# A change to a kernel

A Trainium2 kernel in raw Bass. Each change is traced through the code before it is run; then its result is given, and at the end why.

## The inputs

From the reference program:

~~~python
D_MODEL = 1024
BATCH = 1
SEQ = 256
DEPTH = 2
GRID_W = 64
CTX_LEN = 256
MIX_WIDTH = D_MODEL
A_WIDTH = MIX_WIDTH // 2
B_WIDTH = MIX_WIDTH - A_WIDTH
SHORT_CONV_W = 3
CONFORMER_CONV_W = 31
AB_IN = 3 * A_WIDTH + 2 * B_WIDTH
C_HEAD_DIM = 64
C_V_DIM = 2 * C_HEAD_DIM
C_HEADS = (MIX_WIDTH // 2) // C_V_DIM
C_QK = C_HEADS * 2 * C_HEAD_DIM
C_V = C_HEADS * C_V_DIM
HY_WIDTH = MIX_WIDTH - C_V
CD_IN = 2 * C_QK + C_V + 3 * HY_WIDTH
Q_BLOCK = 128
ROPE_THETA = 10000.0
HY_BANDS = 16
HY_EMB = 2 * HY_BANDS + 1
HY_ORDER = 64
HY_MIN_DECAY = math.log(1e-2) / 1.5
HY_MAX_DECAY = math.log(1e-2) / 0.3
N_EXPERTS = 16
EXPERT_FF = 1024
EC_CAPACITY = 2
NORM_EPS = 1e-6
SUBLN_EPS = 1e-5
NA_HEADS = 8
NA_HEAD_DIM = 64
NA_WIN_ROWS = 8
NA_WIN_COLS = 16
NA_QCOL_BLOCK = NA_WIN_COLS
NA_KCOL_BLOCK = 2 * NA_WIN_COLS
SW_HEADS = 8
SW_KV_HEADS = 2
SW_HEAD_DIM = 64
SW_WINDOW = 128
SW_BLOCK = 128
REL_BUCKETS = 32
REL_MAX_DIST = 128
D_FF = 2816
N_BRANCHES = 2
EPS = 1e-6
NEG = -1e30
def setup_inputs(seed=0):
    out = dict(first_inputs(seed))
    for name, value in second_inputs(seed + 1).items():
        if name != "x":
            out[name + "_2"] = value
    return out
def setup_inputs(seed=0):
    import zlib
    import numpy as np
    out = dict(_drawn_inputs(seed))
    spreads = {}
    factors = {'conv_b_bias': 7.278,
     'ln_b_g': 2.731,
     'ln_b_b': 8.0,
     'g_q': 4.969,
     'g_k': 5.701,
     'lam_q2': 8.0,
     'lam_k2': 6.277,
     'g_subln': 3.351,
     'hf_b1': 3.569,
     'hf_freq': 4.902,
     'hf_b2': 2.731,
     'mix_norm_2': 3.719,
     'b_gate_2': 8.0,
     'na_q_norm_2': 8.0,
     'na_k_norm_2': 8.0,
     'na_rpb_2': 4.141,
     'sw_q_norm_2': 8.0,
     'sw_k_norm_2': 8.0,
     'sw_sink_2': 8.0,
     't5_rel_table_2': 8.0}
    for name, (base, spread) in spreads.items():
        noise = np.random.default_rng([zlib.crc32(name.encode()), seed]).standard_normal(out[name].shape)
        drawn = base * np.exp(spread * noise) if base else spread * noise
        out[name] = jnp.asarray(drawn.astype(out[name].dtype))
    for name, factor in factors.items():
        out[name] = (out[name] * factor).astype(out[name].dtype)
    return out
~~~

## The kernel

This version passes the check below. Parts that the changes do not touch are left out, as marked.

~~~python
import math
import numpy as np
import concourse.bass as bass
from concourse import mybir
F32 = mybir.dt.float32
ACT = mybir.ActivationFunctionType
ALU = mybir.AluOpType
AX = mybir.AxisListType
P = 128
D = 1024
KB = D // P
T = 256
NS = 2
TT = T // P
# ... lines 15 to 17 left out
NE, CAP = 16, 32
# ... lines 19 to 31 left out
SLOTS, SLOT = 12, 2048
# ... lines 33 to 35 left out
    at, out = 0, {}
# ... lines 37 to 110 left out
def late_constants():
# ... lines 112 to 119 left out
    hot = (np.arange(32)[:, None] == bucket[None]).astype(np.float32)
    return np.concatenate([by_rows(na)[::-1], by_rows(sw)[::-1], padded(hot)], axis=1).astype(np.float32)
# ... lines 122 to 126 left out
    def up(self, key=None, steps=1):
        self.n += steps * self.unit
        if key is not None:
            assert key not in self.table, key
            self.table[key] = self.n
        return self.sem, steps * self.unit
    def at(self, key):
        return self.sem, 1 if self.known is None else self.known[key]
# ... lines 135 to 139 left out
    def wait_ge(self, sem, value):
        if value > self.seen.get(sem.name, 0):
            self.seen[sem.name] = value
            self.eng.wait_ge(sem, value)
class Box:
    pass
def chunk_plan(a):
    plan = []
    def add(name, src):
        plan.append((name, src, src.shape[0] // P))
# ... lines 150 to 158 stand in the diff
                for q in range(KB // 2):
                    rows = w[l, e, :, 2 * P * q:2 * P * (q + 1)] if (e, which) == (NE - 1, 2) else w[l, e, 2 * P * q:2 * P * (q + 1), :]
                    add(("expert", l, e, which, q), rows)
    column = lambda g, j: a["w_in_ab"][0][:, AW * AB_COLUMN[g] + P * j:AW * AB_COLUMN[g] + P * j + P]
    step = lambda kind, j: add(("in_ab", kind, j), np.concatenate([column(g, j) for g in AB_GROUPS[kind]], axis=1))
    for c in range(KB // 2):
        for h in range(2):
            add(("ada_columns", h, c), a["w_ada"][0, :, D * h + 256 * c:D * h + 256 * c + 256])
        if c < FIRST_STEPS:
            step(*AB_STEPS[c])
    for n, (kind, j) in enumerate(AB_STEPS):
        if n >= FIRST_STEPS:
            step(kind, j)
        for l, pair, q in AB_QUARTERS[n] if n >= FIRST_STEPS else []:
            ada_quarter(l, pair, q)
        if n == FIRST_STEPS - 1:
            for l, pair, q in sum(AB_QUARTERS[:FIRST_STEPS], []):
                ada_quarter(l, pair, q)
    for jp in dict.fromkeys(j // 2 for j in AB_OUT_ORDER):
# ... lines 178 to 184 stand in the diff
    experts(0)
    ada_section(1, 4)
    for c0 in (512, 768, 0, 256, 1024, 1280, *(conv_chunk(*x) for x in CONVS)):
        add(("in_cd", c0), a["w_in_cd"][0][:, c0:c0 + 256])
    for c in range(KB // 2):
        add(("out_cd", c), a["w_out_cd"][0][:, 256 * c:256 * c + 256])
    ada_section(1, 5)
    experts(1)
    def ffn(l, n):
        gate, up, down = (a[f"ffn{n}_w_{x}_2"][l] for x in ("gate", "up", "down"))
# ... lines 195 to 213 left out
_QUARTERS = [(l, pair, q) for l, pair in ((0, 1), (0, 2), (1, 0)) for q in range(KB // 2)]
# ... lines 215 to 252 left out
def memory(nc):
    M = Box()
    base = -(-(nc.sbuf_usable_end - nc.sbuf_bytes_remaining) // 32) * 32
    top = [base]
    def put(name, at, *shape):
        n = math.prod(shape)
        assert at + 4 * n <= nc.sbuf_usable_end, (name, at, n)
        part = nc.alloc_sbuf_tensor_at(name, [P, n], F32, offset=at)[:, :]
        if len(shape) == 1:
            return part
        names = "abcd"[:len(shape)]
        return part.rearrange(f"p ({' '.join(names)}) -> p {' '.join(names)}", **dict(zip(names, shape)))
    def hold(name, *shape):
        at = top[0]
# ... lines 267 to 276 left out
    M.ring = [hold(f"ring{s}", 2 * SLOT) for s in range(SLOTS // 2)]
    M.H, M.U = hold("hidden", NS, KB, T), hold("normed", NS, KB, T)
    M.vec, M.kept = hold("vectors", NVEC), hold("kept", NKEPT)
    M.lvec = hold("layer_vectors", LAYERS, NLVEC)
    M.sinks = hold("sinks", LAYERS, SW_H)
    modulation = top[0]
    M.MOD = hold("modulation", 2, 6, KB, NS)
    M.FOLD = hold("folded_gains", 2, 2, KB, NS)
    M.small = hold("small", 256)
    M.cond = M.small.rearrange("p (k m) -> p k m", k=KB)
    M.eps = hold("epsilons", 2)
    arena = top[0]
    assert arena + 4 * ARENA <= nc.sbuf_usable_end
    M.banks = [nc.alloc_psum_tensor(f"bank{b}", [P, 512], F32) for b in range(8)]
    end1 = ARENA - NMIDDLE - 2048 - TT * 2 * T
    far = Carve(end1, ARENA)
    M.dft, M.HF = far("dft", TT, 2 * T), far("filter_freq", 4, AW)
    M.COS, M.SIN = far("cos", T), far("sin", T)
    at = far.at
    M.idft, M.htok = far("idft", 4, T), Carve(at, ARENA)("hf_taps", TT, AW)
    ab = M.ab = Box()
    c = Carve(0, end1)
    M.ada_row, M.ada_turned = c("ada_row", 512), c("ada_turned", 2, 32)
    after_ada = c.at
    ab.sq, ab.SG = c("ab_squares", 2, 512), c("ab_sigmoid", 512)
    low = c.at
    ab.rinv, ab.mean, ab.GI = c("ab_rinv", 512), c("ab_mean", 512), c("ab_gate_in", 512)
    ab.PA, ab.PB = c("ab_pad_a", NS, T + 2), c("ab_pad_b", NS, T + TAPS_B - 1)
    ab.Z = c("ab_z", JB, NS * T)
    results = c.at
    ab.Y = c("ab_y", KB, NS * T)
    high = c.at
    ab.z, ab.turns, ab.arg, ab.hid = c("hf_z", T), c("hf_turns", T), c("hf_arg", T), c("hf_hidden", T)
    ab.fw1, ab.fw2, ab.fw3 = c("hf_w1", 64), c("hf_w2", 64), c("hf_w3", AW)
    ab.sum = c("ab_ln_sum", 512)
    ab.first_sq = ab.Y.rearrange("p (s i) n -> p s i n", s=NS)
    ab.ones = ab.mean[:, 0:P]
    ab.decay = ab.Y[:, JB:JB + TT, :]
    M.moe = []
    for l in range(2):
        m = Box()
        S = NS - l
        m.streams = tuple(range(S))
        n = 2 * S * KB * NE + 2 * S * NE + 16
        c = Carve(end1 - n, end1)
        m.WR, m.shift, m.groups = c(f"moe{l}_router", S, KB, 2, NE), c(f"moe{l}_shift", S * NE), c(f"moe{l}_groups", S * NE)
        m.root, m.rinv = c(f"moe{l}_root", 8), c(f"moe{l}_rinv", 8)
        m.U2T = (M.U if S == NS else M.U[:, 0:1]).rearrange("p s k t -> p (s k t)").rearrange("p (b d) -> p b d", d=D)
        if l == 0:
            first, second, third = Carve(after_ada, low), Carve(low + 2 * SLOT, results), Carve(results, high)
            last = Carve(high + SLOT, end1 - n)
        else:
            first = second = third = last = Carve(2048, end1 - n - 4 * SLOT)
        if l:
            third = Carve(0, 2048)
        at = -(-third.at // 8) * 8
        m.XE = third(f"moe{l}_chosen", KB, EG, NS * CAP)
        m.SG, m.HT = first(f"moe{l}_silu", 512), first(f"moe{l}_turned", 4, 4 * CAP)
        m.OH = first(f"moe{l}_hot", 2 * S, EG * CAP)
        m.SW = second(f"moe{l}_scatter", S * T)
        m.YG = (last if l else third)(f"moe{l}_results", S, D)
        m.logits = m.YG[:, 0, 0:T]
        m.AF, m.POS, m.tmp = last(f"moe{l}_affinity", TT, S * NE), last(f"moe{l}_slot", TT, S * NE), last(f"moe{l}_tmp", TT * S, NE)
        m.m8, m.mx, m.sm = last(f"moe{l}_max8", 8), last(f"moe{l}_max", TT * S), last(f"moe{l}_sum", TT * S)
        if l:
            m.ada_row, m.ada_turned = last("ada_late_row", 2 * P), last("ada_late_turned", 2 * 4 * NS)
# ... lines 343 to 347 left out
    M.more_ring = {0: [[chunk("ring_filter_freq", end1 + TT * 2 * T), chunk("ring_pads", -(-low // 8) * 8)],
                       [chunk("ring_z", -(-low // 8) * 8 + SLOT), chunk("ring_filter", -(-high // 8) * 8)]],
                   1: [[put("ring_low", arena + 4 * n, 2 * SLOT)], [put("ring_high", arena + 4 * (n + 2 * SLOT), 2 * SLOT)],
                       [put("ring_far", arena + 4 * end1, 2 * SLOT)],
                       [M.H[:, 1].rearrange("p k t -> p (k t)"), M.U[:, 1].rearrange("p k t -> p (k t)")]]}
# ... lines 353 to 357 left out
    cd.Q, cd.K, cd.V = c("cd_q", HEADS, T), c("cd_k", HEADS, NS * T), c("cd_v", NS * TT, HEADS * P)
    cd.PROD, cd.GO, cd.UT = c("cd_product", JB, T), c("cd_gate_out", JB, T), c("cd_product_t", TT, AW)
    cd.sq, cd.rinv = c("cd_squares", 2, 512), c("cd_rinv", 512)
# ... lines 361 to 363 left out
    cd.root, cd.tinv = c("cd_root", NS * TT), c("cd_token_rinv", NS * TT)
    cd.diag = cd.rinv.rearrange("p (c t) -> p c t", c=NS * TT)
# ... lines 366 to 368 left out
    M.squares = {"moe0": ab.sq, "moe1": m.SG.rearrange("p (n t) -> p n t", n=2), "cd": cd.sq}
    cd.last_sq = [M.moe[0].SG, cd.sq[:, 1], cd.sq[:, 0]]
    M.squares_sum = {"moe0": ab.SG, "moe1": m.HT.rearrange("p a b -> p (a b)")[:, 0:T], "cd": cd.rinv}
# ... lines 372 to 377 left out
    y.sw_mask, y.hot = ctx_u[:, 0:512].rearrange("p (t k) -> p t k", t=TT), ctx_u[:, 512:1024]
# ... lines 379 to 381 left out
    y.rinv = put("late_rinv", modulation, T)
# ... lines 383 to 407 left out
    return M
def section_of(M, sec):
    if sec == 4:
        return 2, (3, 0), M.ada_row[:, 0:2 * P], M.ada_turned[:, 1, 0:8 * NS]
    return 3, (3, 2 * P), M.moe[1].ada_row, M.moe[1].ada_turned
def turned_of(M, l, pair):
    return M.ada_turned[:, (3 * l + pair) % 2, :].rearrange("p (c j s) -> p c j s", c=4, j=4)
# ... lines 415 to 420 stand in the diff
SWAP_BANK = {"k": (6, 7, 6, 7), "q": (6, 7, 4, 5)}
def vec_of(M):
    def vec(name, i=0, n=1):
        at = VEC[name][0] + i
        return M.vec[:, at:at + n]
    return vec
def kept_of(M, name):
    at, n = KEPT[name]
# ... lines 429 to 431 left out
        at = LVEC[name][0] + i
# ... lines 433 to 446 left out
    S = Box()
    S.tensor = Signal(nc, "tensor_done", known)
    S.scalar = Signal(nc, "scalar_done", known)
    S.vector = Signal(nc, "vector_done", known)
    S.pool = Signal(nc, "pool_done", known)
    S.chunk = Signal(nc, "chunk_free", known)
    S.landed = [Signal(nc, f"landed{s}", known, 16) for s in range(SLOTS + 12)]
    S.into = {n: Signal(nc, f"in_{n}", known, 16) for n in
              ("vectors", "kept", "x", "ctx", "filter", "decay", "dft", "middle", "idft", "layers", "late", "sw_bias", "na_bias")}
    S.distance = Signal(nc, "out_distance", known, 16)
    S.sent = Signal(nc, "out_sent", known, 16)
    return S
class Ring:
    def __init__(self, plan, M, S):
        self.plan, self.S = plan, S
# ... lines 462 to 466 left out
        at = lambda *name: self.index[name] // 2
        come = self.come = [at("expert", 0, 0, 0, 0), at("expert", 1, 0, 0, 0) + 2]
        go = [at("expert", 0, NE // 2, 0, 0), at("gate", 0, 1, 0)]
        waiting, self.place, self.before = list(range(own)), {}, {}
        last = {}
        for p in range(-(-len(plan) // 2)):
# ... lines 473 to 479 left out
            self.place[p], self.before[p] = x, last.get(x)
            last[x] = p
    def slots(self, i, n):
        pieces = self.places[self.place[i // 2]]
        at = i % 2
# ... lines 485 to 488 left out
        before = self.before[i // 2]
# ... lines 490 to 507 left out
def sync_program(nc, a, out, M, S, ring):
# ... lines 509 to 520 left out
    for i, n in transfers(ring.plan):
# ... lines 522 to 528 left out
        for piece, (to, chunks) in enumerate(ring.slots(i, n)):
            last = piece == len(ring.slots(i, n)) - 1
            src = a["stream"][i * P * SLOT:(i + n) * P * SLOT].rearrange("(p n) -> p n", p=P)[:, SLOT * piece:SLOT * (piece + chunks)]
            nc.sync.dma_start(to, src).then_inc(*ring.arrival(i).up(i if last else None))
# ... lines 533 to 545 left out
def tensor_program(nc, M, S, ring):
    pe = Engine(nc.tensor)
    done, V, A, I = S.tensor, S.vector, S.scalar, S.into
    vec, bank = vec_of(M), M.banks
    ident, ones, halves, swap = (kept_of(M, n) for n in ("ident", "ones", "halves", "rope_swap"))
    U = M.U
    def mm(o, lhsT, rhs, start, stop):
        return nc.tensor.matmul(o, lhsT, rhs, start=start, stop=stop, skip_group_check=True)
# ... lines 554 to 575 left out
    def ada_part(l, pair, q, used=None):
        if q == 0:
            pe.wait_ge(*A.at(("ada_row",) + ((l, pair - 1) if pair else (l - 1, 2)) if (l, pair) != (0, 1) else ("ada_column", KB // 2 - 1)))
        tiles = [ring.tile(("ada", l, pair, h, q)) for h in range(2)]
        for h in range(2):
            pe.wait_ge(*ring.landed(("ada", l, pair, h, q)))
        for kk in range(2):
            k = 2 * q + kk
            for j in range(4):
                ins = mm(bank[ADA_BANKS[l, pair][0]][32 * j:32 * j + 32, :], M.cond[:, k, :], tiles[j // 2][:, kk, 512 * (j % 2):512 * (j % 2) + 512],
                         k == 0, k == KB - 1)
                if used and (kk, j) == (0, 0):
                    ins.then_inc(*ring.free(*used))
        ins.then_inc(*ring.free(("ada", l, pair, 1, q), 2))
    def ada_turn(l, pair):
        pe.wait_ge(*A.at(("ada_row", l, pair)))
        for c in range(4):
            ins = turn(bank[ADA_BANKS[l, pair][1]][:, P * c:P * c + P], M.ada_row[:, P * c:P * c + P])
        ins.then_inc(*done.up(("ada_turn", l, pair)))
# ... lines 595 to 604 left out
        _, (b, at), row, _ = section_of(M, sec)
# ... lines 606 to 609 left out
    def filter_step(n):
        ab = M.ab
        if n < 2:
            w, x, rows = ((ab.fw1, ab.z, 33), (ab.fw2, ab.hid, 64))[n]
            if n == 0:
                pe.wait_ge(*I["filter"].at("all"))
                pe.wait_ge(*A.at(("ab", "root", 0)))
# ... lines 617 to 631 left out
            pe.wait_ge(*V.at(("filter_taps", TT - 1)))
        pe.wait_ge(*I["dft"].at("all"))
        for t in range(TT):
            ins = mm(bank[b][:, :], M.dft[:, t, f * P:f * P + P], M.htok[:, t, :], t == 0, t == TT - 1)
        ins.then_inc(*done.up(("filter", 3, f)))
    def square_sums_of(squares, S_, b, last):
        for t in range(TT):
            for i in range(S_):
# ... lines 640 to 648 stand in the diff
        m, S_ = M.moe[l], NS - l
        if k == 0:
            pe.wait_ge(*V.at((f"moe{l}", "weights")))
# ... lines 652 to 657 stand in the diff
            for n in range(4):
                kk, i = k - k % together + n // S_, n % S_
# ... lines 660 to 666 stand in the diff
            ins.then_inc(*done.up((f"moe{l}", "logits")))
        if k >= 2:
            pe.wait_ge(*A.at((f"moe{l}", "tokens", k - 2)))
        elif l == 0:
            pe.wait_ge(*A.at(("ada_turned", 1, 0)))
        for i in range(S_):
            for t in range(TT):
                ins = turn(bank[6 + k % 2][:, P * (2 * i + t):P * (2 * i + t) + P], M.H[:, i, k, P * t:P * t + P])
        ins.then_inc(*done.up((f"moe{l}", "tokens", k)))
    def project_back(l, tag, kind, rhs, w, order):
        for c in range(KB // 2):
# ... lines 678 to 680 left out
            for half in range(2):
# ... lines 682 to 684 left out
                    pe.wait_ge(*V.at((tag, "back", n - 4)))
                for i, k in enumerate(order):
                    if tag == "ab" and n == 0:
                        pe.wait_ge(*(A.at(("y_b", k - JB)) if k >= JB else V.at(("y_a", k))))
                    if tag == "cd" and n == 0:
                        pe.wait_ge(*V.at(("hyena_gated", k - HEADS) if k >= HEADS else ("attended", k)))
                    ins = mm(bank[b][:, 0:w], tile[:, k, P * half:P * half + P], rhs[:, k, :], i == 0, i == KB - 1)
# ... lines 692 to 697 stand in the diff
        pe.wait_ge(*V.at("pads_zero"))
        for n in range(6):
            ins = mm(bank[4][:, 0:T], ab.PB[:, 0, 0:P], ab.PA[:, 0, 0:T], n == 0, n == 5)
        ins.then_inc(*done.up("zeros"))
        pe.wait_ge(*V.at("ones"))
        for s in range(NS):
            for i in range(JB):
# ... lines 705 to 745 left out
        for n, (kind, j) in enumerate(AB_STEPS):
# ... lines 747 to 759 left out
            if n >= FIRST_STEPS - 1:
                for i, quarter in enumerate(AB_QUARTERS[n] if n >= FIRST_STEPS else sum(AB_QUARTERS[:FIRST_STEPS], [])):
                    ada_part(*quarter, (("ada_columns", 1, KB // 2 - 1), 4) if (n, i) == (FIRST_STEPS - 1, 0) else None)
# ... lines 763 to 771 left out
            if n == 1:
                pe.wait_ge(*V.at(("filter_taps", TT - 1)))
                pe.wait_ge(*S.pool.at(("ln_squares", JB - 1)))
                mm(bank[5][:, :], ones, ab.sum, True, True).then_inc(*done.up("ln_sum"))
        pe.wait_ge(*A.at("ln_root"))
        pe.wait_ge(*V.at(("centred", 0)))
        project_back(0, "ab", "out_ab", ab.Y, 512, (*range(JB, KB), *range(JB)))
    def moe(l):
# ... lines 780 to 788 stand in the diff
        ins.then_inc(*done.up((tag, "affinity")))
        if l == 0:
            ada_part(1, 1, 1)
            ada_part(1, 1, 2)
        else:
            for q in range(KB // 2):
                section_part(5, q)
        pe.wait_ge(*V.at((tag, "slots")))
        for t in range(TT):
            ins = turn(bank[4][:, R * t:R * t + R], m.cum[0:R, P * t:P * t + P])
        ins.then_inc(*done.up((tag, "slots")))
        if l == 0:
            ada_part(1, 1, 3)
# ... lines 802 to 804 left out
        def scatter(g):
            pe.wait_ge(*V.at((tag, "hot_w", g)))
            for i in range(S_):
                for t in range(TT):
                    ins = turn(bank[GATHER[0]][:, (2 * i + t) * P:(2 * i + t + 1) * P], m.OH[:, 2 * i + t, :])
            ins.then_inc(*done.up((tag, "scatter", g)))
        XE = m.XE
        GATE, UP, TURN, DOWN, OUT = 0, 1, 3, 4, 5
# ... lines 813 to 821 stand in the diff
                for i in range(S_):
                    c = S_ * P * (k % 2) + P * i
                    for t in range(TT):
                        ins = mm(bank[b][:, c:c + P], m.U2T[:, 2 * i + t, P * k:P * k + P], m.OH[:, 2 * i + t, :],
                                 t == 0, t == TT - 1)
            ins.then_inc(*done.up((tag, "gather", g, q)))
        def into(g, e, which, q):
            if q == 0 and e:
# ... lines 830 to 867 left out
                pe.wait_ge(*V.at((tag, "out", g, n - 3, S_ - 1)))
            for i in range(S_):
                ins = mm(bank[b][:, T * i:T * i + T], m.YG[:, i, P * n:P * n + P], m.SW[:, T * i:T * i + T], True, True)
            ins.then_inc(*done.up((tag, "out", g, n)))
        for g in range(NE // EG):
            for e in range(EG):
                if e == 0:
                    gather(g, 0)
# ... lines 876 to 882 stand in the diff
                    for q in range(KB // 2):
                        into(g, e, 0, q)
                for q in range(KB // 2):
                    into(g, e, 1, q)
                if (l, g, e) == (0, 0, 0):
                    pe.wait_ge(*V.at((tag, "places")))
                    ada_turn(1, 1)
                if e == 0:
# ... lines 891 to 920 left out
    def mixer_cd():
# ... lines 922 to 931 left out
        mm(bank[5][:, :], ones, flat(cd.diag), True, True).then_inc(*done.up(("cd", "rinv")))
# ... lines 933 to 940 left out
        def norm_head(what, h, n):
            b = 4 + h % 2
            if what == "q" or h >= 2:
                pe.wait_ge(*A.at((what, "root", h - 2) if h >= 2 else ("k", "root", h + 2)))
# ... lines 945 to 951 left out
        def rope_q(h):
            pe.wait_ge(*V.at(("q", "normed", h)))
            pe.wait_ge(*(A.at(("q", "root", h)) if h >= 2 else V.at(("k", "sines", h + 2))))
# ... lines 955 to 1086 left out
    def distance_bias():
# ... lines 1088 to 1090 left out
        mm(bank[TURN_BANK][0:SW_H, :], y.table[0:32, :], y.hot[0:32, :], True, True).then_inc(*done.up("distance"))
    def layer(l, rest):
# ... lines 1093 to 1109 left out
        def ffn(n, squares, between=None):
# ... lines 1111 to 1117 left out
            def turned(c):
                pe.wait_ge(*V.at((tag, l, "hid", c)))
                pe.wait_ge(*(A.at((tag, l, "hidden", c - 1)) if c else A.at((tag, l, "root"))))
# ... lines 1121 to 1222 left out
            last = groups - 2
            for c in range(last):
# ... lines 1225 to 1234 left out
            for c in (last, last + 1):
                pe.wait_ge(*ring.landed(("down", l, n, c)))
                pe.wait_ge(*A.at((tag, l, "hidden", c)))
            for what in DOWN:
                for c in (last, last + 1):
                    ins = down(c, what)
                    if (what, c) == ("S4 B22", last):
# ... lines 1242 to 1254 left out
    def mixer_2(l, project, rest):
# ... lines 1256 to 1262 left out
        before = None
        for what, first_chunk in (("qa", 0), ("ka", 2), ("qs", 6)):
            for c in range(2):
# ... lines 1266 to 1274 left out
                if (what, c) == ("ka", 0):
                    pe.wait_ge(*V.at(("mix", l, "inverse")))
                    for t in range(TT):
                        ins = turn(bank[7][:, T + P * t:T + P * t + P], y.rinv[:, P * t:P * t + P])
# ... lines 1279 to 1351 left out
        def branch(p, n):
# ... lines 1353 to 1363 left out
            last = (p, n) == (KB // 2 - 1, 1)
            ins.then_inc(*(ring.free(name, 4) if last else done.up(("branch", l, p, n))))
# ... lines 1366 to 1402 left out
def scalar_program(nc, a, M, S, ring):
    act = Engine(nc.scalar)
    done, V, TE, I = S.scalar, S.vector, S.tensor, S.into
    vec, bank = vec_of(M), M.banks
    H, U = M.H, M.U
    MAIN, SUB = M.eps[:, 0:1], M.eps[:, 1:2]
    def load(name, dst, src, key=None):
        nc.scalar.dma_start(dst, src).then_inc(*I[name].up(key))
    def root(key, o, total, scale, eps):
        nc.scalar.activation(o, total, ACT.Sqrt, bias=eps, scale=scale).then_inc(*done.up(key))
    def shifted(tag, l, n, streams):
        for k in range(KB):
            for s in streams:
# ... lines 1416 to 1418 left out
    def ada_row(l, pair):
        act.wait_ge(*S.chunk.at(("ada", l, pair, 1, KB // 2 - 1)))
        nc.scalar.copy(M.ada_row, bank[ADA_BANKS[l, pair][0]][:, :]).then_inc(*done.up(("ada_row", l, pair)))
    def ada_turned(l, pair):
        act.wait_ge(*TE.at(("ada_turn", l, pair)))
        if 3 * l + pair >= 2:
            act.wait_ge(*V.at(("ada",) + divmod(3 * l + pair - 2, 3)))
        nc.scalar.copy(turned_of(M, l, pair), bank[ADA_BANKS[l, pair][1]][:, :].rearrange("p (c j m) -> p c j m", c=4, j=4)[:, :, :, 0:NS]).then_inc(*done.up(("ada_turned", l, pair)))
# ... lines 1427 to 1432 left out
        _, (b, at), _, turned = section_of(M, sec)
# ... lines 1434 to 1436 left out
        ab = M.ab
# ... lines 1438 to 1444 left out
    def mixer_ab():
        ab = M.ab
        load("vectors", M.vec, a["vectors"], "all")
        load("kept", M.kept, a["kept"], "all")
        table = lambda n, function: nc.scalar.activation(ab.GI[:, n:n + 1], MAIN, function).then_inc(*done.up())
# ... lines 1450 to 1458 left out
        table(1, ACT.Sqrt)
        for s in range(NS):
            act.wait_ge(*TE.at(("ab", "sum", s)))
            root(("ab", "root", s), ab.rinv[:, s * T:s * T + T], bank[5 - s][:, 0:T], 1.0 / D, MAIN)
# ... lines 1463 to 1507 left out
        root("ln_root", ab.rinv, bank[5][:, :], 1.0 / AW, MAIN)
# ... lines 1509 to 1513 left out
    def square(tag, k, streams):
        n = len(streams)
# ... lines 1516 to 1519 left out
        before = k - 3 if own else k - 2
# ... lines 1521 to 1523 left out
    def moe(l, before):
        m, S_ = M.moe[l], NS - l
        tag = f"moe{l}"
        def tokens(k):
            act.wait_ge(*TE.at((tag, "tokens", k)))
            nc.scalar.copy(m.U2T[:, :, P * k:P * k + P], bank[6 + k % 2][:, 0:2 * S_ * P].rearrange("p (b d) -> p b d", d=P)).then_inc(*done.up((tag, "tokens", k)))
        for k in range(KB):
            act.wait_ge(*V.at((before, "back", k)))
            square(tag, k, m.streams)
            if k == KB - 1:
                act.wait_ge(*TE.at((tag, "routed", k)))
# ... lines 1535 to 1542 stand in the diff
        if l == 0:
            ada_row(1, 1)
        else:
            section_row(5)
            section_turned(5)
        def scatter(g):
            act.wait_ge(*TE.at((tag, "scatter", g)))
            nc.scalar.copy(m.SW, bank[2][:, 0:S_ * T]).then_inc(*done.up((tag, "scatter", g)))
        def last_down():
            e = EG - 1
            if l == 0:
                nc.scalar.activation(M.cd.root[:, 0:1], MAIN, ACT.Sqrt).then_inc(*done.up())
# ... lines 1555 to 1563 left out
        for g in range(NE // EG):
            for q, b in ((0, 2), (2, 6)):
                act.wait_ge(*TE.at((tag, "gather", g, q)))
# ... lines 1567 to 1591 left out
    def cd_square(k):
        act.wait_ge(*V.at(("moe0", "out", NE // EG - 1, k, NS - 1)))
        square("cd", k, (0, 1))
    def mixer_cd():
# ... lines 1596 to 1600 left out
        root(("cd", "root"), cd.root, bank[0][:, 0:NS * TT], 1.0 / D, MAIN)
# ... lines 1602 to 1606 left out
        def norm_head(what, h, n, var):
# ... lines 1608 to 1611 left out
            root((what, "root", h), var[:, h, :], bank[4 + h % 2][:, 0:n], 1.0 / DH, MAIN)
# ... lines 1613 to 1619 left out
        act.wait_ge(*V.at(("ada", 1, 2)))
# ... lines 1621 to 1645 left out
        def sub_root(h):
            act.wait_ge(*TE.at(("sub_sum", h)))
            root(("sub_root", h), cd.Y[:, h, :], bank[5][:, T:2 * T], 1.0 / P, SUB)
# ... lines 1649 to 1679 left out
    def layer(l):
        y = M.late
        def squares(name, to, before):
            for p in range(KB // 2):
                act.wait_ge(*before(p))
                if by_quarters(l, name):
                    half, t = QUARTERS[p]
                    part = lambda x: x[:, 4 * half:4 * half + 4, P * t:P * t + P]
                    nc.scalar.activation(part(to), part(y.h0), ACT.Square).then_inc(*done.up((name, l, "square", p)))
                    continue
                nc.scalar.activation(to[:, 2 * p:2 * p + 2, :], y.h0[:, 2 * p:2 * p + 2, :], ACT.Square).then_inc(*done.up((name, l, "square", p)))
        def ffn(n):
# ... lines 1692 to 1696 left out
            for c in range(groups):
# ... lines 1698 to 1701 left out
                if c == 0:
                    act.wait_ge(*TE.at((tag, l, "sum")))
                    root((tag, l, "root"), y.rinv_t, bank[TURN_BANK][:, 0:TT], 1.0 / D, MAIN)
# ... lines 1705 to 1723 left out
        root(("mix", l, "root"), y.rinv, bank[7][:, 0:T], 1.0 / D, MAIN)
        for i, (what, c) in enumerate(HEADS_ORDER):
# ... lines 1726 to 1735 left out
            root(("head_root", l, what, c), inv, bank[6][:, 0:w], 1.0 / DH, MAIN)
# ... lines 1737 to 1780 left out
def vector_program(nc, M, S, ring):
    dve = Engine(nc.vector)
    done, A, TE, I = S.vector, S.scalar, S.tensor, S.into
    v = nc.vector
    vec, bank = vec_of(M), M.banks
    H, U = M.H, M.U
    def scaled(tag, l, n, streams, rinv):
        for k in range(KB):
            for i, s in enumerate(streams):
                v.scalar_tensor_tensor(out=U[:, s, k, :], in0=H[:, s, k, :], scalar=M.FOLD[:, l, n, k, s:s + 1],
                                       in1=rinv[:, i * T:i * T + T], op0=ALU.mult, op1=ALU.mult).then_inc(*done.up((tag, "scaled", k, s)))
# ... lines 1792 to 1795 left out
    def ada(l, pair):
        turned = turned_of(M, l, pair)
        dve.wait_ge(*A.at(("ada_turned", l, pair)))
        for j in range(4):
            sec, k = 2 * pair + j // 2, 4 * (j % 2)
            bias = vec("b_ada", (l * 6 + sec) * KB + k, 4).rearrange("p (k o) -> p k o", o=1).broadcast_to([P, 4, NS])
            ins = v.tensor_tensor(M.MOD[:, l, sec, k:k + 4, :], turned[:, :, j, :], bias, ALU.add)
            ins.then_inc(*done.up(("ada", l, pair) if j == 3 else None))
    def section(sec):
# ... lines 1805 to 1808 left out
        v.tensor_tensor(to, turned, bias, ALU.add).then_inc(*done.up(("ada", 1, 2) if sec == 4 else ("ada_late",)))
    def fold(l, n):
        g = vec("g_ffn" if n else "g_mix", l * KB, KB)
        dve.wait_ge(*done.at(("ada", l, 2 if n else 0)))
# ... lines 1813 to 1816 left out
        ab = M.ab
# ... lines 1818 to 1831 left out
        ab = M.ab
# ... lines 1833 to 1838 left out
            dve.wait_ge(*I["decay"].at("all"))
            dve.wait_ge(*TE.at(("filter", 2, t)))
            v.tensor_tensor(M.htok[:, t, :], bank[5][:, :], ab.decay[:, t, :], ALU.mult).then_inc(*done.up(("filter_taps", t)))
    def back(tag, kind, l, streams):
        for n in range(KB):
            c, half = divmod(n, 2)
            dve.wait_ge(*(S.chunk.at((kind, c)) if half else TE.at((tag, "back", n))))
            for i, s in enumerate(streams):
# ... lines 1847 to 1852 stand in the diff
        v.memset(M.eps[:, 1:2], SUB_EPS).then_inc(*done.up("eps"))
        v.memset(M.cond, 0.0).then_inc(*done.up("cond_zero"))
        v.memset(ab.PA, 0.0).then_inc(*done.up())
        v.memset(ab.PB, 0.0).then_inc(*done.up("pads_zero"))
        v.memset(ab.ones, 1.0).then_inc(*done.up("ones"))
        dve.wait_ge(*I["ctx"].at("all"))
        for i in range(JB):
            x = flat(H[:, 1, 2 * i:2 * i + 2, :])
            v.tensor_tensor(ab.first_sq[:, 1, i, :], x, x, ALU.mult).then_inc(*done.up(("ab", "square", 1, i)))
        def whitened(k, s):
            v.tensor_tensor(U[:, s, k, :], H[:, s, k, :], ab.rinv[:, s * T:s * T + T], ALU.mult).then_inc(*done.up(("ab", "scaled", k, s)))
        for s in range(NS):
            invert(("ab", "root", s), ab.rinv[:, s * T:s * T + T])
# ... lines 1866 to 1869 left out
        for c in range(KB // 2):
# ... lines 1871 to 1875 left out
            v.tensor_tensor(M.MOD[:, 0, 0:2, ks, :], turned[:, c], bias[:, :, ks, :].broadcast_to([P, 2, 2, NS]),
                            ALU.add).then_inc(*done.up(("ada", 0, 0) if c == KB // 2 - 1 else None))
# ... lines 1878 to 1913 left out
        for n, (kind, j) in enumerate(AB_STEPS):
# ... lines 1915 to 1923 left out
            if n - 1 in AB_PAIRS:
                ada(*AB_PAIRS[n - 1])
# ... lines 1926 to 1934 left out
        invert("ln_root", ab.rinv)
        for j in range(JB):
            v.tensor_tensor(ab.Z[:, j, :], ab.Z[:, j, :], ab.rinv, ALU.mult).then_inc(*done.up(("whitened", j)))
        for j in AB_OUT_ORDER[1:]:
            gated(j)
        ada(*AB_PAIRS[len(AB_STEPS) - 1])
# ... lines 1941 to 1945 left out
    def router_weights(l):
# ... lines 1947 to 1949 left out
        one = m.groups.rearrange("p (s e) -> p s e", s=len(m.streams))
# ... lines 1951 to 1955 left out
                dve.wait_ge(*done.now())
        for s in m.streams:
            for n, x in enumerate((M.FOLD[:, l, 1, :, s], M.MOD[:, l, 3, :, s])):
                x = x.rearrange("p (k o) -> p k o", o=1).broadcast_to([P, KB, NE])
                last = (s, n) == (m.streams[-1], 1)
                v.tensor_tensor(m.WR[:, s, :, n, :], w, x, ALU.mult).then_inc(*done.up((f"moe{l}", "weights") if last else None))
    def moe(l):
# ... lines 1963 to 1970 stand in the diff
        spread = lambda x: x.rearrange("p (a o) -> p a o", o=1).broadcast_to([P, TT * S_, NE])
        rinv = m.rinv[:, 0:TT * S_]
        dve.wait_ge(*A.at((tag, "root")))
        v.reciprocal(rinv, m.root[:, 0:TT * S_]).then_inc(*done.up())
        dve.wait_ge(*done.now())
        dve.wait_ge(*TE.at((tag, "logits")))
        v.tensor_tensor(m.tmp, logits, spread(rinv), ALU.mult).then_inc(*done.up())
        dve.wait_ge(*done.now())
        by_token = m.tmp.rearrange("p (t s) e -> p t (s e)", t=TT)
        v.tensor_tensor(by_token, by_token, wide(m.shift, TT), ALU.add).then_inc(*done.up())
# ... lines 1981 to 1992 left out
        for _ in range(CAP // 8):
            dve.wait_ge(*done.now())
            v.max(m.m8[0:R, :], src[0:R, :]).then_inc(*done.up())
            dve.wait_ge(*done.now())
            v.match_replace(dst[0:R, :], m.m8[0:R, :], src[0:R, :], -1.0).then_inc(*done.up())
            src, dst, spare = dst, spare, dst
        dve.wait_ge(*done.now())
        v.tensor_scalar(m.mask[0:R, :], src[0:R, :], 0.0, None, ALU.is_lt).then_inc(*done.up())
        dve.wait_ge(*done.now())
        v.tensor_tensor_scan(m.cum[0:R, :], m.ones_row[0:R, :], m.mask[0:R, :], 0.0, ALU.mult, ALU.add).then_inc(*done.up())
        dve.wait_ge(*done.now())
        v.tensor_tensor(m.cum[0:R, :], m.cum[0:R, :], m.mask[0:R, :], ALU.mult).then_inc(*done.up((tag, "slots")))
        dve.wait_ge(*TE.at((tag, "slots")))
        v.tensor_copy(m.POS.rearrange("p t r -> p (t r)"), bank[4][:, 0:TT * R]).then_inc(*done.up((tag, "places")))
        dve.wait_ge(*done.now())
        def hot(g, i, t):
            slot_no = kept_of(M, "slot_no").rearrange("p (o j) -> p o j", o=1).broadcast_to([P, EG, CAP])
            part = m.OH[:, 2 * i + t, :].rearrange("p (e j) -> p e j", j=CAP)
            at = m.POS[:, t, NE * i + EG * g:NE * i + EG * g + EG].rearrange("p (e o) -> p e o", o=1).broadcast_to([P, EG, CAP])
            v.tensor_tensor(part, slot_no, at, ALU.is_equal).then_inc(*done.up())
            return part
        def hot_scaled(g):
            if g:
                dve.wait_ge(*TE.at((tag, "scatter", g - 1)))
            for i in range(S_):
                for t in range(TT):
# ... lines 2019 to 2026 stand in the diff
                    part = hot(g, i, t)
                    dve.wait_ge(*done.now())
                    e = NE * i + EG * g
                    share = m.AF[:, t, e:e + EG].rearrange("p (e o) -> p e o", o=1).broadcast_to([P, EG, CAP])
                    last = (i, t) == (S_ - 1, TT - 1)
                    v.tensor_tensor(part, part, share, ALU.mult).then_inc(*done.up((tag, "hot_w", g) if last else None))
        def gathered(g):
            for q, b in ((1, 5), (3, 7)):
                dve.wait_ge(*TE.at((tag, "gather", g, q)))
# ... lines 2036 to 2047 left out
        def out(g, n):
# ... lines 2049 to 2051 left out
            for i, s in enumerate(m.streams):
# ... lines 2053 to 2057 left out
        for g in range(NE // EG):
            gathered(g)
            hot_weighted(g)
            if g == 0:
                section(5) if l else ada(1, 1)
# ... lines 2063 to 2086 left out
    def mixer_cd():
# ... lines 2088 to 2096 left out
        dve.wait_ge(*A.at(("cd", "root")))
        v.reciprocal(cd.tinv, cd.root).then_inc(*done.up())
# ... lines 2099 to 2102 left out
        dve.wait_ge(*TE.at(("cd", "rinv")))
# ... lines 2104 to 2111 left out
        def norm_head(what, x, h, n, var, gain):
            invert((what, "root", h), var[:, h, :])
            v.scalar_tensor_tensor(out=x[:, h, :], in0=x[:, h, :], scalar=gain, in1=var[:, h, :], op0=ALU.mult, op1=ALU.mult).then_inc(*done.up((what, "normed", h)))
        def rope_head(what, x, h):
            tmp = cd.rinv[:, T * (h % 2):T * (h % 2) + T]
# ... lines 2117 to 2230 left out
        at = LVEC[name + "_norm"][0]
        gain = M.lvec[:, l, at + ks[0]:at + ks[-1] + 1].rearrange("p (k o) -> p k o", o=1).broadcast_to([P, len(ks), T])
        v.tensor_tensor(U[:, 0, ks[0]:ks[-1] + 1, :], M.late.h0[:, ks[0]:ks[-1] + 1, :], gain, ALU.mult).then_inc(*done.up((name, l, "gained", ks[-1])))
    def quarter_gained(l, name, half, t):
        at = LVEC[name + "_norm"][0] + 4 * half
        gain = M.lvec[:, l, at:at + 4].rearrange("p (k o) -> p k o", o=1).broadcast_to([P, 4, P])
        part = lambda x: x[:, 4 * half:4 * half + 4, P * t:P * t + P]
        dve.wait_ge(*done.now())
        v.tensor_tensor(part(U[:, 0]), part(M.late.h0), gain, ALU.mult).then_inc(*done.up((name, l, "gained", half, t)))
# ... lines 2240 to 2246 left out
    def layer(l):
# ... lines 2248 to 2265 left out
        def ffn(n):
# ... lines 2267 to 2280 left out
            def pair(b):
                return bank[b][:, :].rearrange("p (n t) -> p n t", n=2)
            def first_sums(c):
# ... lines 2284 to 2287 left out
                v.tensor_tensor(y.C1, pair(PRODUCTS[c % 2][0]), wide(y.first, 2), ALU.add).then_inc(*done.up((tag, l, "x", c)))
            def more_sums(c):
# ... lines 2290 to 2294 left out
                v.tensor_tensor(y.C2, pair(b), wide(y.C1[:, 1, :], 2), ALU.add).then_inc(*done.up())
                dve.wait_ge(*done.now())
                v.tensor_tensor(y.C22, y.C2[:, 0, :], bank[b][:, T:2 * T], ALU.add).then_inc(*done.up((tag, l, "z", c)))
            def last_sums(c):
                dve.wait_ge(*S.chunk.at(("up", l, n, c)))
                dve.wait_ge(*done.now())
                v.tensor_tensor(y.C2, y.C2, pair(PRODUCTS[c % 2][2]), ALU.add).then_inc(*done.up((tag, l, "w", c)))
# ... lines 2302 to 2322 left out
            invert((tag, l, "root"), y.rinv_t, (tag, l, "inverse"))
# ... lines 2324 to 2379 left out
            def quarter_hidden(i):
                half, t = QUARTERS[i]
                part = h0[:, 4 * half:4 * half + 4, P * t:P * t + P]
                dve.wait_ge(*TE.at((tag, l, "quarter", i)))
                v.scalar_tensor_tensor(out=part, in0=bank[QUARTER_BANK[i]][:, :].rearrange("p (n t) -> p n t", t=P), scalar=0.5,
                                       in1=part, op0=ALU.mult, op1=ALU.add).then_inc(*done.up(("hidden", l, tag, i)))
# ... lines 2386 to 2417 left out
        invert(("mix", l, "root"), y.rinv, ("mix", l, "inverse"))
        gain = {"qa": y.g8[l][:, 0:1], "ka": lvec("na_k_norm"), "qs": y.g8[l][:, 1:2], "ks": lvec("sw_k_norm")}
        def copy_heads(what, c):
            n = 1 if what == "ks" else 2
            to, got = head_of(M, what, c), bank[HEADS_BANK[what, c]][:, 0:n * T]
            tokens = wide(y.rinv, n)
# ... lines 2424 to 2431 left out
        def norm_heads(what, c):
# ... lines 2433 to 2435 left out
            part = head_of(M, what, c)
            invert(("head_root", l, what, c), inv)
            v.scalar_tensor_tensor(out=part, in0=part, scalar=gain[what], in1=inv, op0=ALU.mult, op1=ALU.mult).then_inc(*done.up(("head_normed", l, what, c)))
# ... lines 2439 to 2484 left out
        def gates(n):
            c, half = divmod(n, 2)
            dve.wait_ge(*(S.chunk.at(("in_2", l, 9 + c)) if half else TE.at(("gate", l, n))))
            v.tensor_tensor(y.GATES[:, n, :], bank[VALUES_BANK[n % 2]][:, 0:T], y.rinv, ALU.mult).then_inc(*done.up(("gate", l, n)))
# ... lines 2489 to 2515 left out
def pool_program(nc, a, M, S, ring):
    pool = Engine(nc.gpsimd)
    done, V, A, TE, I = S.pool, S.vector, S.scalar, S.tensor, S.into
# ... lines 2519 to 2529 left out
        gate, up, tw = ring.tile(("gate", l, n, 0)), ring.tile(("up", l, n, 0)), y.TW[0]
# ... lines 2531 to 2538 left out
    ab = M.ab
# ... lines 2540 to 2549 left out
    squares_added("moe0")
# ... lines 2551 to 2553 left out
    late = [(flat(y.NA_MASK), 0, 512), (flat(y.sw_mask), 512, 1024), (y.hot, 1024, 1536)]
# ... lines 2555 to 2565 left out
    for t in range(TT):
        for h in range(0, SW_H, 2):
            mask = y.sw_mask[:, t, :].rearrange("p (o k) -> p o k", o=1).broadcast_to([P, 2, T])
            part = y.SW_BIAS[:, h:h + 2, t, :]
            nc.gpsimd.tensor_tensor(part, part, mask, ALU.add).then_inc(*done.up(("sw_bias", t) if h == SW_H - 2 else None))
    for l in range(LAYERS):
# ... lines 2572 to 2575 left out
        for t in range(TT):
            for h in range(0, NA_H, 2):
                mask = y.NA_MASK[:, t, :].rearrange("p (o k) -> p o k", o=1).broadcast_to([P, 2, T])
                part = y.NA_BIAS[:, h:h + 2, t, :]
                nc.gpsimd.tensor_tensor(part, part, mask, ALU.add).then_inc(*done.up(("na_bias", l, t) if h == NA_H - 2 else None))
        weights_summed(l, 2)
def program(nc, a, out, plan, known):
    M, S = memory(nc), signals(nc, known)
# ... lines 2584 to 2604 left out
def kernel(**inputs):
# ... lines 2606 to 2608 left out
    def build(known):
# ... lines 2610 to 2612 left out
        out = nc.dram_tensor("out", (D, T), F32, kind="ExternalOutput").ap()
# ... lines 2614 to 2618 left out
~~~

## The check

Each version is built for the chip and then run in the instruction-level simulator with its race detector on. The run must end, and the outputs must be finite and agree with the reference within bounds. A version can fail by a data race, a semaphore race, a deadlock, NaN or inf, wrong values, a read of memory that it has not written, or a refusal by the build. The simulator fills memory that was never written with NaN and refuses most reads of bytes that still belong to an earlier tile. The race detector takes semaphore waits and drains, with what follows from them, as order. Queue order serves between TensorE's matmuls and transposes, except in the row-tile case below; on another engine it does not order a compute instruction's write after an earlier compute instruction's read, whatever the distance. It also counts as data races, when nothing orders them, two engines on one PSUM bank and 32-partition quadrant, reads included; two matmuls from different row tiles of one tiling mode into one bank and quadrant; and two Pool instructions in which different Q7 cores both read or both write the same 16 partitions, the cores being counted from each operand's start partition. A wait on an engine's compute instruction covers its earlier compute instructions. Most reads of SBUF or PSUM bytes last written under another tensor's name are refused, padding included.

## Change 1, to the kernel above

~~~diff
--- before.py
+++ after.py
@@ -150,9 +150,6 @@
     def ada_quarter(l, pair, q):
         for h in range(2):
             add(("ada", l, pair, h, q), a["w_ada"][l, 2 * P * q:2 * P * (q + 1), D * (2 * pair + h):D * (2 * pair + h + 1)])
-    def ada(l, pair):
-        for q in range(KB // 2):
-            ada_quarter(l, pair, q)
     def experts(l):
         for e in range(NE):
             for which, w in enumerate((a["w_gate"], a["w_up"], a["w_down"])):
@@ -178,7 +175,10 @@
         add(("in_ab", "out", jp), np.concatenate([column("gate_out", 2 * jp + jj) for jj in range(2)], axis=1))
     for c in range(KB // 2):
         add(("out_ab", c), a["w_out_ab"][0][:, 256 * c:256 * c + 256])
-    ada(1, 1)
+        if c == 1:
+            ada_quarter(1, 1, 0)
+    for q in range(1, KB // 2):
+        ada_quarter(1, 1, q)
     def ada_section(l, sec):
         for q in range(KB // 2):
             add(("ada_section", l, sec, q), a["w_ada"][l, 2 * P * q:2 * P * (q + 1), D * sec:D * sec + D])
@@ -415,6 +415,7 @@
 BACK_BANKS = {"ab": (4, 5, 1, 2), "cd": (2, 3, 4, 5)}
 CD_FIRST = KB - 3
 SHIFT_BANK = (3, 1)
+SUM_BANK = (5, 2)
 ADA_BANKS = {(l, pair): (6, 7) for l, pair in ((0, 1), (0, 2), (1, 0))} | {(1, 1): (3, 4)}
 SPECTRUM_BANK = {0: 2, 2: 3, 1: 0, 3: 1}
 TIME_BANK = (6, 0, 1, 7)
@@ -640,9 +641,10 @@
                 c = t * S_ + i
                 ins = mm(bank[b][:, c:c + 1], squares[:, T * i + P * t:T * i + P * t + P], ones[:, 0:1], (c, last) == (0, False), last)
         return ins
-    def square_sums(tag, S_, b):
+    def first_square_sums(tag, S_, b):
         pe.wait_ge(*S.pool.at((tag, "squares", KB - 2)))
         square_sums_of(M.squares_sum[tag], S_, b, False)
+    def last_square_sums(tag, S_, b):
         pe.wait_ge(*A.at((tag, "square", KB - 1)))
         square_sums_of(M.squares[tag][:, (KB - 1) % 2], S_, b, True).then_inc(*done.up((tag, "sum")))
     def route(l, tag, k):
@@ -652,6 +654,8 @@
             for kk in range(KB):
                 ins = mm(bank[SHIFT_BANK[l]][:, 0:S_ * NE], ones, m.WR[:, :, kk, 1, :], kk == 0, kk == KB - 1)
             ins.then_inc(*done.up((f"moe{l}", "shift")))
+        if k == KB - 1:
+            first_square_sums(f"moe{l}", S_, SUM_BANK[l])
         pe.wait_ge(*V.at((tag, "back", k)))
         together = 4 // S_
         if k % together == together - 1:
@@ -660,7 +664,7 @@
                 ins = mm(bank[0][32 * n:32 * n + 32, 0:T], m.WR[:, i, kk].rearrange("p w e -> p (w e)"), M.H[:, i, kk, :], kk < together, k == KB - 1)
             ins.then_inc(*done.up((f"moe{l}", "routed", k)))
         if k == KB - 1:
-            square_sums(f"moe{l}", NS - l, 2)
+            last_square_sums(f"moe{l}", S_, SUM_BANK[l])
             pe.wait_ge(*A.at((f"moe{l}", "logits")))
             for t in range(TT):
                 ins = mm(bank[4][:, S_ * NE * t:S_ * NE * t + S_ * NE], m.logits[:, P * t:P * t + P], m.groups, t == 0, t == TT - 1)
@@ -692,6 +696,9 @@
                     if n and i == KB // 2:
                         route(l, tag, n - 1)
                 ins.then_inc(*(ring.free(name) if half else done.up((tag, "back", n))))
+            if (tag, c) == ("ab", 1):
+                pe.wait_ge(*V.at(("moe0", "shift")))
+                ada_part(1, 1, 0)
         route(l, tag, KB - 1)
     def mixer_ab():
         ab = M.ab
@@ -780,9 +787,6 @@
         m, S_ = M.moe[l], NS - l
         R = S_ * NE
         tag = f"moe{l}"
-        if l == 0:
-            pe.wait_ge(*V.at((tag, "shift")))
-            ada_part(1, 1, 0)
         pe.wait_ge(*V.at((tag, "affinity")))
         for t in range(TT):
             ins = turn(bank[5][0:R, P * t:P * t + P], m.AF[:, t, :])
@@ -813,9 +817,19 @@
         GATHER = (2, 5, 6, 7)
         def gather(g, q):
             b = GATHER[q]
+            if (g, q) == (0, 0):
+                for i in range(S_):
+                    for t in range(TT):
+                        pe.wait_ge(*V.at((tag, "hot", 0, i, t)))
+                        for k in range(2):
+                            c = S_ * P * k + P * i
+                            ins = mm(bank[b][:, c:c + P], m.U2T[:, 2 * i + t, P * k:P * k + P], m.OH[:, 2 * i + t, :],
+                                     (i, t, k) == (0, 0, 0), t == TT - 1)
+                ins.then_inc(*done.up((tag, "gather", g, q)))
+                return
             if g and q:
                 pe.wait_ge(*V.at((tag, "out", g - 1, max(n for n in range(KB) if OUT + n % 3 == b), S_ - 1)))
-            pe.wait_ge(*V.at((tag, "hot", g)))
+            pe.wait_ge(*V.at((tag, "hot", g, S_ - 1, TT - 1)))
             if g and q == 0:
                 pe.wait_ge(*A.at((tag, "scatter", g - 1)))
             for k in (2 * q, 2 * q + 1):
@@ -876,7 +890,10 @@
                     if (l, g) == (1, 0):
                         pe.wait_ge(*V.at((tag, "cleared")))
                     for q in range(KB // 2):
-                        if q < KB // 2 - 1:
+                        if g == 0 and q % 2 == 0:
+                            for ahead in ((1,), (2, 3))[q // 2]:
+                                gather(g, ahead)
+                        if g and q < KB // 2 - 1:
                             gather(g, q + 1)
                         into(g, e, 0, q)
                 else:
@@ -1535,8 +1552,10 @@
                 nc.scalar.copy(m.logits, bank[0][:, 0:T]).then_inc(*done.up((tag, "logits")))
             if k:
                 tokens(k - 1)
+            if (l, k) == (0, KB - 2):
+                nc.scalar.activation(m.root[:, 4:5], MAIN, ACT.Sqrt).then_inc(*done.up())
         act.wait_ge(*TE.at((tag, "sum")))
-        root((tag, "root"), m.root[:, 0:TT * S_], bank[2][:, 0:TT * S_], 1.0 / D, MAIN)
+        root((tag, "root"), m.root[:, 0:TT * S_], bank[SUM_BANK[l]][:, 0:TT * S_], 1.0 / D, MAIN)
         act.wait_ge(*V.at((tag, "logits")))
         nc.scalar.activation(m.tmp, m.tmp, ACT.Exp).then_inc(*done.up((tag, "exp")))
         tokens(KB - 1)
@@ -1847,6 +1866,9 @@
                 ins = v.scalar_tensor_tensor(out=H[:, s, n, :], in0=bank[BACK_BANKS[tag][n % 4]][:, i * T:i * T + T], scalar=M.MOD[:, l, 2, n, s:s + 1],
                                              in1=H[:, s, n, :], op0=ALU.mult, op1=ALU.add)
                 ins.then_inc(*done.up((tag, "back", n) if s == streams[-1] else None))
+            if n == 1:
+                dve.wait_ge(*TE.at((f"moe{l}", "shift")))
+                v.tensor_copy(M.moe[l].shift, bank[SHIFT_BANK[l]][:, 0:len(streams) * NE]).then_inc(*done.up((f"moe{l}", "shift")))
     def mixer_ab():
         ab = M.ab
         v.memset(M.eps[:, 0:1], EPS).then_inc(*done.up())
@@ -1963,8 +1985,6 @@
         m, S_ = M.moe[l], NS - l
         R = S_ * NE
         tag = f"moe{l}"
-        dve.wait_ge(*TE.at((tag, "shift")))
-        v.tensor_copy(m.shift, bank[SHIFT_BANK[l]][:, 0:R]).then_inc(*done.up((tag, "shift")))
         v.memset(m.ones_row, 1.0).then_inc(*done.up())
         logits = bank[4][:, 0:TT * S_ * NE].rearrange("p (a e) -> p a e", e=NE)
         af = m.AF.rearrange("p t (s e) -> p (t s) e", e=NE)
@@ -2019,8 +2039,7 @@
                     part = hot(g, i, t)
                     dve.wait_ge(*done.now())
                     c = t * S_ + i
-                    last = (i, t) == (S_ - 1, TT - 1)
-                    v.tensor_scalar(part, part, m.rinv[:, c:c + 1], None, ALU.mult).then_inc(*done.up((tag, "hot", g) if last else None))
+                    v.tensor_scalar(part, part, m.rinv[:, c:c + 1], None, ALU.mult).then_inc(*done.up((tag, "hot", g, i, t)))
         def hot_weighted(g):
             for i in range(S_):
                 for t in range(TT):
~~~

### Trace

1. Hunks in order.
 - Plan: `ada` goes; `ada_quarter(1, 1, 0)` sits after `out_ab` chunk 1, quarters 1 to 3 after chunk 3.
 - `SUM_BANK = (5, 2)` is new.
 - `square_sums` splits into a first part (Pool's sum) and a last part (square 7).
 - `route`: at k = 7 the first part precedes the `back` wait; the last part stays after the routing matmuls.
 - `project_back`: for ("ab", c = 1), a wait on `shift`, then `ada_part(1, 1, 0)` into bank 3. `moe` loses that pair.
 - `gather(0, 0)` goes tile by tile on bank 2; gather 2 moves in the g = 0 loop.
 - ScalarE: a Sqrt into `m.root[:, 4:5]` at (l, k) = (0, 6); `root` reads `SUM_BANK[l]`.
 - VectorE: the shift copy moves from `moe` to `back` at n = 1; `hot` keys become per (g, i, t).

2. Ring order. The plan now reads out_ab 0, out_ab 1, ada q0 (h = 0, 1), out_ab 2, out_ab 3, ada q1 to q3. TensorE uses out_ab 0 (n = 0, 1), out_ab 1 (n = 2, 3), then `ada_part(1, 1, 0)`, because the new lines stand in the `for c` body after both halves. Then come out_ab 2, 3, and in `moe` q = 1, 2, 3. Use and release orders agree: `ring.free(name)` at n = 3, then `ring.free(("ada", l, pair, 1, q), 2)`. An ada chunk is 256 x 1024 values, 2048 per partition; an out_ab chunk is 8 x 256 = 2048. Two chunks moved together keep the parity of pairs, and `at("expert", 0, 0, 0, 0)` keeps its index. The printed plan has no other call of the removed `ada`.

3. Can the early `ada_part` deadlock? Its q = 0 wait is `A.at(("ada_row", 1, 0))`. `route(0, "ab", 0)`, run at n = 1, already waits for `("ada_turned", 1, 0)`, a later step on the same quarter set. Another wait is V `("moe0", "shift")`. VectorE gives that after back n = 1, needing the TensorE `shift` increment in `route(0)`, inside n = 1, before out_ab chunk 0 is freed. TensorE is at the end of n = 3, so nothing points forward.

4. Bank 3 from there on. Only the quadrants' q = 0 matmuls carry start (k == 0). The ab back banks are 4, 5, 1, 2, routing uses 0, the tokens 6 and 7, the sums 5, the logits 4. No matmul in bank 3 falls between q = 0 and q = 1 to 3, so the partial sum and its written bits survive. The shift values in bank 3 are read out before, by the V wait.

5. Shift copy. `done.up((f"moe{l}", "shift"))` now occurs once, in `back`, for l = 0 (32 columns) and l = 1 (16), matching `S * NE` of `m.shift`. Could its bytes still be in use by an older tensor at n = 1? `m.shift` lies between `m.WR` and `m.groups`. The matmuls into `SHIFT_BANK[l]` already read `m.WR`, whose weights VectorE wrote; the body filling `groups` is partly left out. The add in `moe` comes after `dve.wait_ge(*done.now())`, so the same-engine read is ordered, which the Trainium skill's Vector engine page demands. For l = 1, bank 1 is outside the cd banks 2 to 5, so no collision there.

6. First part of the sums at `route(l, tag, 7)`. Is the bank still being drained by VectorE? For ab, bank 5 held n = 5; for cd, bank 2 held n = 4. `route(l, tag, 6)` ran during n = 7 and waited V `("back", 6)`, covering both. VectorE's possible current read, back 7, is bank 2 for ab and bank 5 for cd: the other one each time. That explains the pair (5, 2), and the same-bank collision is avoided.

7. Is there a cycle through Pool? The wait is on `(tag, "squares", 6)`, needing square 6 of ScalarE. ScalarE reaches square 6 after `tokens(4)`, which needs `route(4)`, past. Square 7 is not needed for the first part. No cycle.

8. The group across the split. `start` is `(c, last) == (0, False)`: only the very first column matmul clears bits. The rest overwrite on clear bits, and the last part adds. The PSUM page states that start clears the bank's bits and that unflagged writes accumulate where set. Between the parts only bank 0 is written. ScalarE's `root` reads bank 5 or 2 after `sum`; the affinity transposes into bank 5 wait for V `affinity`, which follows VectorE's wait on A `root`. For l = 1, gather into bank 2 waits for `hot`, later still.
 Does `mixer_cd` call the removed `square_sums`? Those lines are left out; `cd.last_sq` with three tiles and `CD_FIRST = KB - 3` point to its own use of `square_sums_of`.

9. Extra Sqrt. `m.root` has 8 columns; l = 0 uses 0 to 3, so column 4 is spare and never read. The input `MAIN` is set at the start. The bytes sit beyond `groups`; by then ScalarE has waited V `back` 6 and TE `tokens` 5, so earlier filter and ln_sum reads on TensorE and VectorE work are behind it.

10. `gather(0, 0)`, S_ = 2. Order: (i, t, k) = (0,0,0) columns 0:128 with start; (0,0,1) columns 256:384, bits clear, overwrite; (0,1,0) and (0,1,1) add; then i = 1 in 128:256 and 384:512 likewise; last (1,1,1). Layout `S_ * P * k + P * i` equals the former one. For S_ = 1 the columns are 0:128 and 128:256. Interleaving is harmless because no second start occurs.
 Each reads `m.OH[:, 2 * i + t, :]` after V `("hot", 0, i, t)`, whose increment is on the scaling multiply, the last write of that slice; VectorE meanwhile writes other slices. U2T blocks 0 and 1 were ordered by A `tokens` waits in `route(3)`.
 Bank 2's previous reader is VectorE's back 7 (l = 0) or ScalarE's root (l = 1), both before hot on VectorE.

11. Gathers at g = 0: q = 0 gives gather 1, into 0, into 1; q = 2 gives gather 2, gather 3, into 2, into 3. Each into follows its gather. Does gather 3 (bank 7, U2T blocks 6 and 7) still follow `tokens(7)`, which ScalarE does after exp? It stands after into 0, whose input is copied by ScalarE from gather 0, behind `tokens(7)` in that program; the wait itself is in left-out lines, and gather 3's place relative to into 0 is what it was. Gather 2 is merely later. `hot_weighted(0)` rewrites OH after `gathered`, which waits gather 3, TensorE's last. ScalarE takes 0 then 2, VectorE 1 then 3: no inversion.

12. For g > 0 the `hot` key with (S_ - 1, TT - 1) is the last increment of `hot_scaled(g)`, as formerly. Keys are unique per (g, i, t). No printed line uses the old `hot` key.

13. Weighing: no fault was found in printed lines. The riskiest access is the early sum into bank 5 or 2, closed by `route(6)`'s `pe.wait_ge(*V.at((tag, "back", k)))`; remaining risk lies in left-out users of removed names. Forecast: it passes.

Verdict before the run: it passes the check (chance of passing: 88 in 100).

### Result

The version passed the check. It also gave the right result on a Trainium2 chip.

## Why change 1 passed

A near version failed with a data race:

~~~text
PsumBankConflict: PSUM bank conflict (core 0): DVE READ(bank2) and the earlier PE WRITE(bank2) both use PSUM bank 2, partitions 0-31, and nothing orders them: the earlier instruction is PE instruction #552 and engine DVE is only synchronized with PE instructions through #548.
Prior Instruction I-1801 :  PE Matmult out=[dt.float32@bank2_set+3:[[512, 128], [1, 1]]] in=[dt.float32@kept_58_set+128:[[544, 128], [1, 1]], dt.float32@ab_sigmoid_74_set+384:[[512, 128], [1, 128]]] start_tensor_calc=False stop_tensor_calc=False tile_size=(128, 128) tile_position=(0, 0) 
[cut]
~~~

From that version to this one:

~~~diff
--- before.py
+++ after.py
@@ -416,4 +416,5 @@
 CD_FIRST = KB - 3
 SHIFT_BANK = (3, 1)
+SUM_BANK = (5, 2)
 ADA_BANKS = {(l, pair): (6, 7) for l, pair in ((0, 1), (0, 2), (1, 0))} | {(1, 1): (3, 4)}
 SPECTRUM_BANK = {0: 2, 2: 3, 1: 0, 3: 1}
@@ -655,5 +656,5 @@
             ins.then_inc(*done.up((f"moe{l}", "shift")))
         if k == KB - 1:
-            first_square_sums(f"moe{l}", S_, 2)
+            first_square_sums(f"moe{l}", S_, SUM_BANK[l])
         pe.wait_ge(*V.at((tag, "back", k)))
         together = 4 // S_
@@ -664,5 +665,5 @@
             ins.then_inc(*done.up((f"moe{l}", "routed", k)))
         if k == KB - 1:
-            last_square_sums(f"moe{l}", S_, 2)
+            last_square_sums(f"moe{l}", S_, SUM_BANK[l])
             pe.wait_ge(*A.at((f"moe{l}", "logits")))
             for t in range(TT):
@@ -1555,5 +1556,5 @@
                 nc.scalar.activation(m.root[:, 4:5], MAIN, ACT.Sqrt).then_inc(*done.up())
         act.wait_ge(*TE.at((tag, "sum")))
-        root((tag, "root"), m.root[:, 0:TT * S_], bank[2][:, 0:TT * S_], 1.0 / D, MAIN)
+        root((tag, "root"), m.root[:, 0:TT * S_], bank[SUM_BANK[l]][:, 0:TT * S_], 1.0 / D, MAIN)
         act.wait_ge(*V.at((tag, "logits")))
         nc.scalar.activation(m.tmp, m.tmp, ACT.Exp).then_inc(*done.up((tag, "exp")))
~~~

The easiest place to break is the early half of the square sums, which `route(l, tag, 7)` now issues before `pe.wait_ge(*V.at((tag, "back", k)))`. VectorE may still be reading the n = 7 product then.

`BACK_BANKS[tag][n % 4]` puts n = 7 in bank 2 for "ab" and bank 5 for "cd". `SUM_BANK = (5, 2)` takes the other bank each time. Its last users, n = 5 for "ab" and n = 4 for "cd", are read out already, because `route(l, tag, 6)` ran inside n = 7 after waiting for `back` 6.

The near version used bank 2 for both layers. Its message names a PE write at `bank2_set+3` reading `ab_sigmoid_74_set+384`. That is c = 3 (i = 1, t = 1), the last of the four matmuls of the first half for layer 0. PE #552 less four is #548, the point through which DVE was synchronized, likely the end of n = 7. The DVE read is likely the `back` 7 read; the printed part of the message does not give its instruction.

The deciding rule is in the message and the Trainium skill's PSUM page: two engines may not access one bank and quadrant unordered. This version also gave the right result on a chip; no chip run of the near version is shown.

The trace in hindsight. The forecast was right. Step 6 decided it: it computed which bank `back` 7 reads for "ab" and "cd", and closed the sum's bank with the wait on `back` 6 in `route(6)`. The near version's message confirms that this was the live danger. Step 5 on `groups`, step 8 on `mixer_cd` and step 11 on the wait inside `into` rested on left-out lines. The pass settles the doubt about users of removed names for this build, and shows no deadlock from the early `ada_part` or the moved gather in the simulator.

To carry over. When PSUM matmuls are moved ahead of a wait on another engine's readout, work out which bank that engine may still be reading, for each layer's bank table, and find the earlier wait that frees the bank now written.
